# A change to a kernel

A Trainium2 kernel in Tile. Each change is traced through the code before it is run; then its result is given, and at the end why.

## The inputs

From the reference program:

~~~python
D_MODEL = 1024
BATCH = 1
SEQ = 512
DEPTH = 2
CHUNK = 64
RMS_EPS = 1e-6
DN_WIDTH = D_MODEL // 2
DN_DHEAD = 128
DN_HEADS = DN_WIDTH // DN_DHEAD
DN_CONV = 4
SA_WIDTH = D_MODEL // 4
SA_DHEAD = 64
SA_HEADS = SA_WIDTH // SA_DHEAD
SA_DKV = SA_DHEAD
IDX_HEADS = 4
IDX_DHEAD = 64
IDX_TOPK_MAX = 256
Q_BLOCK = 128
HG_WIDTH = D_MODEL // 4
HG_DHEAD = 64
HG_HEADS = HG_WIDTH // HG_DHEAD
D_MIX = DN_WIDTH + SA_WIDTH + HG_WIDTH
D_FF = 2816
FFN_CONV = 3
SPLIT_SIZES = (DN_WIDTH, DN_WIDTH, DN_WIDTH, DN_WIDTH, DN_HEADS, DN_HEADS,
               SA_WIDTH, SA_DKV, SA_DKV, IDX_HEADS * IDX_DHEAD, IDX_DHEAD, IDX_HEADS,
               HG_WIDTH, HG_WIDTH, HG_WIDTH, HG_WIDTH)
D_IN = sum(SPLIT_SIZES)
SPLIT_POINTS = tuple(int(p) for p in np.cumsum(SPLIT_SIZES)[:-1])
kernel_name = 'hybrid_parallel_heads_streaming_encoder'
_drawn_inputs = setup_inputs
def setup_inputs(seed: int = 0) -> dict:
    key = jax.random.key(seed)
    ks = jax.random.split(key, 16)
    f32 = jnp.float32
    nrm = lambda k, s: jax.random.normal(k, s, f32)
    x = nrm(ks[0], (BATCH, SEQ, D_MODEL))
    w_in = nrm(ks[1], (DEPTH, D_MODEL, D_IN)) * D_MODEL ** -0.5
    dn_conv = nrm(ks[2], (DEPTH, DN_CONV, 3 * DN_WIDTH)) * DN_CONV ** -0.5
    dn_a_log = jnp.log(jax.random.uniform(ks[3], (DEPTH, DN_HEADS), f32, 1.0, 16.0))
    dt = jnp.exp(jax.random.uniform(ks[4], (DEPTH, DN_HEADS), f32,
                                    math.log(1e-3), math.log(1e-1)))
    dn_dt_bias = dt + jnp.log(-jnp.expm1(-dt))
    dn_norm = 1.0 + 0.02 * nrm(ks[5], (DEPTH, DN_DHEAD))
    hg_lb = 0.1 * nrm(ks[6], (DEPTH, HG_WIDTH))
    hg_norm = 1.0 + 0.02 * nrm(ks[7], (DEPTH, HG_DHEAD))
    w_out = nrm(ks[8], (DEPTH, D_MIX, D_MODEL)) * D_MIX ** -0.5
    g_mix_pre = 1.0 + 0.02 * nrm(ks[9], (DEPTH, D_MODEL))
    g_mix_post = 1.0 + 0.02 * nrm(ks[10], (DEPTH, D_MODEL))
    g_ffn_pre = 1.0 + 0.02 * nrm(ks[11], (DEPTH, D_MODEL))
    g_ffn_post = 1.0 + 0.02 * nrm(ks[12], (DEPTH, D_MODEL))
    ffn_w_up = nrm(ks[13], (DEPTH, D_MODEL, 2 * D_FF)) * D_MODEL ** -0.5
    ffn_conv = nrm(ks[14], (DEPTH, FFN_CONV, 2 * D_FF)) * FFN_CONV ** -0.5
    ffn_w_down = nrm(ks[15], (DEPTH, D_FF, D_MODEL)) * D_FF ** -0.5
    return {'x': x, 'w_in': w_in, 'dn_conv': dn_conv, 'dn_a_log': dn_a_log,
            'dn_dt_bias': dn_dt_bias, 'dn_norm': dn_norm, 'hg_lb': hg_lb, 'hg_norm': hg_norm,
            'w_out': w_out, 'g_mix_pre': g_mix_pre, 'g_mix_post': g_mix_post,
            'g_ffn_pre': g_ffn_pre, 'g_ffn_post': g_ffn_post, 'ffn_w_up': ffn_w_up,
            'ffn_conv': ffn_conv, 'ffn_w_down': ffn_w_down}
def setup_inputs(seed=0):
    import zlib
    import numpy as np
    out = dict(_drawn_inputs(seed))
    spreads = {}
    factors = {'hg_lb': 8.0, 'hg_norm': 3.363, 'g_ffn_post': 2.98}
    for name, (base, spread) in spreads.items():
        noise = np.random.default_rng([zlib.crc32(name.encode()), seed]).standard_normal(out[name].shape)
        drawn = base * np.exp(spread * noise) if base else spread * noise
        out[name] = __import__('jax').numpy.asarray(drawn.astype(out[name].dtype))
    for name, factor in factors.items():
        out[name] = (out[name] * factor).astype(out[name].dtype)
    return out
~~~

## The kernel

This version passes the check below. Parts that the changes do not touch are left out, as marked.

~~~python
import math
from contextlib import ExitStack
from itertools import zip_longest
import concourse.bass as bass
import concourse.tile as tile
from concourse import mybir
from concourse._compat import with_exitstack
F32 = mybir.dt.float32
F32R = mybir.dt.float32r
U32 = mybir.dt.uint32
AF = mybir.ActivationFunctionType
OP = mybir.AluOpType
AX = mybir.AxisListType
PSUM = bass.MemoryType.PSUM
L = 2
T = 512
P = 128
NB = 4
D = 1024
KT = 8
NIN = 30
NFF = 22
NEG = -1.0e30
REPL = -3.0e38
EPS = 1e-6
FIRST = 3000
DSA_ORDER = "ddssdqssdssddssdsssddqddds"
POOL_TILES = (1, 2, 10, 11, 12, 13, 14, 15, 16, 17, 19, 29)
C_ID, C_ONES, C_TRI, C_MS, C_MI, C_B0, C_BD, C_HG, C_M16, C_E16, C_N = (
    0, 128, 256, 384, 512, 640, 768, 896, 1216, 1248, 1250)
HG_LEVELS = (16, 8, 4, 2, 1, 0)
@with_exitstack
def hybrid_encoder_kernel(ctx: ExitStack, tc: tile.TileContext, x, win, wout, wup, wdn, gall, gates,
                          dncw, ffcw, vecs, hglb, consts, out):
    nc = tc.nc
    V, S, G, PE, SP = nc.vector, nc.scalar, nc.gpsimd, nc.tensor, nc.sync
    small = ctx.enter_context(tc.tile_pool(name="small", bufs=1, reuse_waits="tile"))
    base = ctx.enter_context(tc.tile_pool(name="base", bufs=1, reuse_waits="tile"))
    ring = ctx.enter_context(tc.tile_pool(name="ring", bufs=2))
    ps = ctx.enter_context(tc.tile_pool(name="ps", bufs=2, space=PSUM))
    def first(n=1):
        return tc.high_priority(offset=n * FIRST)
    def bank(tag, bufs, name):
        return ps.tile([P, 512], F32, name=f"p_{name}", tag=tag, bufs=bufs)
# ... lines 45 to 47 left out
    ds = lambda name="ds": bank("ds", 2, name)
    po_ = lambda name="po": bank("po", 1, name)
    xd = [x[b * P:(b + 1) * P, :] for b in range(NB)]
    def load_x(pool, end=NB, start=0):
        xs = []
        for b in range(start, end):
            xb = pool.tile([P, D], F32, name="xb", tag="xb", bufs=NB)
            SP.dma_start(xb, xd[b])
            xs.append(xb)
        return xs
    def keep_x(b, xb):
        xd[b] = tc.dram_tile([P, D], F32, name="xd")
        SP.dma_start(xd[b], xb)
    cst = small.tile([P, C_N], F32, name="cst")
# ... lines 62 to 65 left out
    onesr = small.tile([P, P], F32R, name="onesr")
    epsc = small.tile([P, 1], F32, name="epsc")
    G.memset(epsc, EPS)
    def sm(shape, name, tag=None, bufs=4):
        return small.tile(shape, F32, name=name, tag=tag or name, bufs=bufs)
    lb = small.tile([P, 2, 2], F32, name="lb")
    oml = small.tile([P, 2, 2], F32, name="oml")
# ... lines 73 to 87 left out
    def rstd(dst, src, scale):
        S.activation(dst, src, AF.Ln, scale=scale, bias=epsc)
        S.activation(dst, dst, AF.Exp, scale=-0.5)
    def explog(after):
        tc.add_manual_dep(S.preload_act_table_set("natural_log_exp_and_others").ins, after.ins.name,
                          mybir.DependencyInfo(mybir.DependencyClass.NoSync, mybir.DependencyReason.DATA),
                          reason="table order")
    def gvec(pool, l, i):
        g = pool.tile([P, D], F32, name="g", tag="g", bufs=2)
        SP.dma_start(g, bass.AP(tensor=gall.tensor, offset=gall.offset + (l * 4 + i) * D,
                                ap=[[0, P], [1, D]]))
        return g
    def split(src, hi, lo, eng=V):
        S.activation(hi, src, AF.Copy)
        eng.tensor_tensor(lo, src, hi.bitcast(F32), op=OP.subtract)
    ahead = []
    def load(src):
        raw = ring.tile([P, D], F32, name="wraw", tag="wraw", bufs=2)
        SP.dma_start(raw, src)
        return raw
    def weight(src, extra=None, eng=V):
        raw = ahead.pop(0) if ahead else load(src)
        if extra is None:
            hi = [ring.tile([P, D], F32R, name="whi", tag="whi", bufs=2)]
            lo = [ring.tile([P, D], F32R, name="wlo", tag="wlo", bufs=2)]
        else:
            hi, lo = extra(), extra()
        n = D // len(hi)
        with first():
            for i, (h, w) in enumerate(zip(hi, lo)):
                split(raw[:, i * n:(i + 1) * n], h, w, eng)
        return hi, lo
    def piece(z, i, n):
        per = D // len(z) // n
        return z[i // per][:, i % per * n:(i % per + 1) * n]
    class Hidden:
        def __init__(self):
            self.hi = [base.tile([P, 4, T], F32R, name="hhi", tag="ht", bufs=4) for _ in range(2)]
            self.lo = [base.tile([P, 4, T], F32R, name="hlo", tag="ht", bufs=4) for _ in range(2)]
    def norm_block(pool, hid, b, xb, g, on_v=False):
        h = pool.tile([P, D], F32, name="hn", tag="hn", bufs=2)
        with first(2):
            both = sm([P, 2], "ss")
            ss, sh = both[:, 0:1], both[:, 1:2]
            for q, s in ((0, sh), (1, ss)):
                c = slice(q * T, (q + 1) * T)
                if on_v:
                    V.tensor_tensor_reduce(h[:, c], xb[:, c], xb[:, c], 1.0, 0.0, OP.mult, OP.add, s)
# ... lines 136 to 139 left out
            for q in range(2):
                c = slice(q * T, (q + 1) * T)
                V.scalar_tensor_tensor(h[:, c], xb[:, c], ss, g[:, c], op0=OP.mult, op1=OP.mult)
                p = ds('tp')
# ... lines 144 to 149 left out
    def mm3(out_, ah, al, bh, bl, start, stop):
        PE.matmul(out_, ah, bh, start=start, stop=False)
        PE.matmul(out_, ah, bl, start=False, stop=False)
        return PE.matmul(out_, al, bh, start=False, stop=stop)
    def project(hid, srcs, cols=((0, T),), eng=V, extra=None):
        ws = [weight(src, extra if i > 1 else None, eng) for i, src in enumerate(srcs)]
        accs = [dn() if i > 1 else mm() for i in range(len(srcs))]
        last = None
        for c0, c1 in cols:
            for (hv, lv), acc in zip(ws, accs):
                for k in range(KT):
                    last = mm3(acc[:, c0:c1], piece(hv, k, P), piece(lv, k, P), hid.hi[k // 4][:, k % 4, c0:c1],
                               hid.lo[k // 4][:, k % 4, c0:c1], k == 0, k == KT - 1)
        return accs, last
    def conv(dst, acc, w, taps):
        with first():
            S.activation(dst, acc, AF.Copy, scale=w[:, taps - 1:taps])
            for s in range(1, taps):
                V.scalar_tensor_tensor(dst[:, s:], acc[:, :T - s], w[:, taps - 1 - s:taps - s], dst[:, s:],
                                       op0=OP.mult, op1=OP.add)
    def down(pool, tiles, src, npair, banks, gp, finish, after, extra, tail):
        part = lambda name: pool[0].tile([P, T], F32, name=name, tag="y1", bufs=2)
        y0, ssa = [], []
        xs = load_x(pool[1])
        for half in range(2):
            acc = [None] * NB
            w = {}
            def block(b, j0, j1):
                if acc[b] is None:
                    acc[b] = banks[half][b]("dn")
                for j in range(j0, j1):
                    hi, lo = w[j]
                    for i in range(2):
                        k = 2 * j + i
                        th, tl = tiles(k)
                        bs = slice(b * P, (b + 1) * P)
                        first = PE.matmul(acc[b], th[:, bs], piece(hi, i, T), start=k == 0, stop=False)
                        if k == 0 and half == 0:
                            tc.add_manual_dep(first.ins, after.ins.name, mybir.DependencyInfo(
# ... lines 189 to 200 left out
            for b in range(NB):
# ... lines 202 to 204 left out
                if half == 0:
                    y = pool[0].tile([P, T], F32, name="y0", tag="y0", bufs=4)
# ... lines 207 to 209 left out
                else:
                    y1 = part("y1")
                    V.tensor_tensor(y1, acc[b], gp[:, T:], op=OP.mult)
                    with first(1):
                        V.tensor_tensor(s, s, ssa[b], op=OP.add)
                        rstd(s, s, 1.0 / D)
# ... lines 216 to 219 left out
    def mix_phase(l, hid):
        def alloc(pool, name, tag=None, bufs=1, n=T, dt=F32):
            return pool.tile([P, n], dt, name=name, tag=tag or name, bufs=bufs)
        with ExitStack() as outer:
            pool = outer.enter_context(tc.tile_pool(name="mix", bufs=1, reuse_waits="tile"))
            inner = outer.enter_context(ExitStack())
            dna = inner.enter_context(tc.tile_pool(name="dna", bufs=1, reuse_waits="tile"))
            late = inner.enter_context(ExitStack())
            dnp = late.enter_context(tc.tile_pool(name="dn", bufs=1, reuse_waits="tile"))
            tiny = lambda shape, name, bufs=2: pool.tile([P] + shape, F32, name=name, tag=name, bufs=bufs)
            cw = pool.tile([P, 12, 4], F32, name="cw")
            SP.dma_start(cw, dncw[l])
            vec = pool.tile([P, 2], F32, name="vec")
            SP.dma_start(vec, vecs[l])
            gb = pool.tile([P, 2, 4], F32, name="gb")
# ... lines 235 to 237 left out
            def proj(i):
                (acc,), last[0] = project(hid, [win[l, i]], eng=G if i in POOL_TILES else V)
                return acc
# ... lines 241 to 243 left out
            def gates_(g):
                zg[g] = alloc(pool, "zg", n=2 * T, bufs=3).rearrange("p (i t) -> p i t", i=2)
                for i in range(2):
                    a = proj((26, 28, 24)[g] + i)
                    with first():
                        S.activation(zg[g][:, i], a, AF.Copy)
                with first():
                    explog(S.activation(zg[g], zg[g], AF.Silu))
            def misc_proj(a):
                mf = alloc(pool, "mf", tag="hraw", bufs=6)
                with first():
                    S.activation(mf, a, AF.Copy)
                p = ds("misc")
                for b in range(NB):
                    PE.transpose(p[:, b * P:(b + 1) * P], mf[:, b * P:(b + 1) * P], ident)
                mt = alloc(pool, "mt")
                S.activation(mt, p, AF.Copy)
                return mt.rearrange("p (b c) -> p b c", b=NB)
            def dsa_stack(sp, i, a=None):
                a = proj(i) if a is None else a
                s0, s1 = [alloc(sp, "qs", bufs=6, dt=F32R) for _ in range(2)]
                lo = alloc(sp, "qlo", tag="rl", bufs=2, dt=F32R)
                with first():
                    S.activation(s0, a, AF.Copy)
                    S.activation(s1[64:128], a[64:128], AF.Copy)
                    V.tensor_tensor(lo, a, s0.bitcast(F32), op=OP.subtract)
                SP.dma_start(s1[0:64].bitcast(F32), lo[64:128].bitcast(F32))
                SP.dma_start(s0[64:128].bitcast(F32), lo[0:64].bitcast(F32))
                return [s0, s1]
            def dsa_keys(sp):
                a = proj(2)
                kh, kih, kl, kil = [alloc(sp, n, dt=F32R) for n in ("kh", "kih", "kl", "kil")]
                with first():
                    S.activation(kh, a, AF.Copy)
                    S.activation(kih[64:128], a[64:128], AF.Copy)
                    V.tensor_tensor(kl, a, kh.bitcast(F32), op=OP.subtract)
                SP.dma_start(kih[0:64].bitcast(F32), kih[64:128].bitcast(F32))
                for half in (slice(0, 64), slice(64, 128)):
                    SP.dma_start(kil[half].bitcast(F32), kl[64:128].bitcast(F32))
                SP.dma_start(kh[64:128].bitcast(F32), kh[0:64].bitcast(F32))
                SP.dma_start(kl[64:128].bitcast(F32), kl[0:64].bitcast(F32))
                return (kh, kl), (kih, kil)
            def stacked(a, s, cols, keys, n):
                PE.matmul(a[:, :n], s[:, cols], keys[0][:, :n], start=True, stop=False)
                PE.matmul(a[:, :n], s[:, cols], keys[1][:, :n], start=False, stop=True)
            def gate_cols(misc):
                wis = tiny([NB, 4], "wis", 1)
                V.tensor_scalar(wis, misc[:, :, 72:76], 1.0 / 16.0, None, op0=OP.mult)
                yy = tiny([2, NB, 4], "yy")
                V.tensor_tensor(yy[:, 0], misc[:, :, 68:72], gb[:, 1:2].to_broadcast([P, NB, 4]), op=OP.add)
                V.tensor_scalar(yy[:, 1], misc[:, :, 64:68], -1.0, None, op0=OP.mult)
                ee = tiny([2, NB, 4], "ee")
                V.scalar_tensor_tensor(ee, yy, -1.0, yy, op0=OP.mult, op1=OP.max)
# ... lines 297 to 312 left out
                pg = ds("gates")
                PE.matmul(pg[:, 0:16], tri, gg.rearrange("p b h -> p (b h)"), start=True, stop=True)
                PE.matmul(pg[:, 16:32], ones, gg.rearrange("p b h -> p (b h)"), start=True, stop=True)
                GG = tiny([2, NB, 4], "GG")
                V.tensor_copy(GG, pg[:, 0:32].rearrange("p (i b h) -> p i b h", i=2, b=NB))
# ... lines 318 to 323 left out
                return wis, beta, GG, gl, Gb, Gd
            def dsa_score(sp, b, qi, keys, wis, bias):
                n = (b + 1) * P
                qs = slice(b * P, (b + 1) * P)
                sc = alloc(sp, "sc", tag=f"sc{b}", n=n)
                for h in range(4):
                    yield
                    a = ds("score")
                    stacked(a, qi[h], qs, keys, n)
                    r = alloc(sp, "rl", bufs=2)
                    S.activation(r[:, :n], a[:, :n], AF.Relu)
                    if h == 0:
                        V.tensor_scalar(sc[:, :n], r[:, :n], wis[:, b, 0:1], None, op0=OP.mult)
                    else:
                        V.scalar_tensor_tensor(sc[:, :n], r[:, :n], wis[:, b, h:h + 1], sc[:, :n],
                                               op0=OP.mult, op1=OP.add)
                G.memset(sc[0:64, n - 64:n], NEG)
                bias[b] = sc[:, :n]
            def dsa_select(bias):
                for i in range(16):
                    m8 = tiny([8], "m8", 2)
                    V.max(m8, bias)
                    V.match_replace(bias, m8, bias, REPL)
                V.tensor_scalar(bias, bias, 0.9 * REPL, NEG, op0=OP.is_gt, op1=OP.mult)
            def dsa_attend(sp, b, qq, keys, misc, bias):
                n = (b + 1) * P
                qs = slice(b * P, (b + 1) * P)
                lgs = []
                mxs = tiny([4], "mxs")
                for h in range(4):
                    a = ds("logit")
                    stacked(a, qq[h], qs, keys, n)
                    lg = alloc(sp, "lg", bufs=4)
                    V.tensor_tensor_reduce(lg[:, :n], a[:, :n], bias, 1.0, -3.0e38, OP.add, OP.max, mxs[:, h:h + 1])
                    lgs.append(lg)
                V.tensor_scalar(mxs, mxs, -0.125, None, op0=OP.mult)
                sums = tiny([4], "sums")
                for h in range(4):
                    S.activation(lgs[h][:, :n], lgs[h][:, :n], AF.Exp, scale=0.125, bias=mxs[:, h:h + 1],
                                 accum_out=sums[:, h:h + 1])
                V.reciprocal(sums, sums)
                for h in range(4):
                    V.tensor_scalar(lgs[h][:, :n], lgs[h][:, :n], sums[:, h:h + 1], None, op0=OP.mult)
                    p = ds("pT")
                    for j in range(b + 1):
                        PE.transpose(p[:, j * P:(j + 1) * P], lgs[h][:, j * P:(j + 1) * P], ident)
                    S.activation(lgs[h][:, :n], p[:, :n], AF.Copy)
                po = po_("dsao")
                for j, h in ((j, 2 * i + r) for i in range(2) for j in range(b + 1) for r in range(2)):
                    PE.matmul(po[64 * (h % 2):64 * (h % 2) + 64, (h // 2) * P:(h // 2 + 1) * P],
                              misc[:, j, 0:64], lgs[h][:, j * P:(j + 1) * P], start=j == 0, stop=j == b)
                pv = po[:, :2 * P].rearrange("p (i t) -> p i t", i=2)
                S.activation(ob[:, :, qs], pv, AF.Copy)
            def dn_proj():
                ts = []
                for hp in range(2):
                    t = alloc(dna, "qkv", n=6 * T, bufs=2)
                    for i in range(6):
                        conv(t[:, i * T:(i + 1) * T], proj(6 + 6 * hp + i), cw[:, 6 * hp + i], 4)
                        if i == 5:
                            explog(S.activation(t, t, AF.Silu))
                            ts += [t[:, :3 * T], t[:, 3 * T:]]
                        yield ts
            def dn_all(ts, cols_):
                wis, beta, GG, gl, Gb, Gd = cols_
                NU = 16
                vu = lambda z: z.rearrange("p (u c) -> p u c", u=NU)
                t2 = lambda name: alloc(dnp, name, tag="t2", bufs=4)
                t4 = lambda name: alloc(dnp, name, n=2 * T, tag="t4", bufs=2)
                z = t2("z16")
                Z = vu(z)
                for q in range(4):
                    s = slice(32 * q, 32 * q + 32)
                    G.tensor_copy(Z[s], ident[s, s].unsqueeze(1).to_broadcast([32, NU, 32]))
                ln = t2("ln")
                G.memset(ln[:, 256:512], 0.0)
                G.memset(ln[:, 256:512:17], 1.0)
                T64 = vu(alloc(dnp, "T64", n=2 * T)[0:64])
                G.memset(T64, 0.0)
                Mt = vu(alloc(dnp, "Mt", n=4 * T))
                U = Mt
                AT = [ts[h][:, 2 * T:].rearrange("p (n c) -> p n c", n=4) for h in range(4)]
                bvt, kdt = vu(alloc(dnp, "bv", n=4 * T)), vu(alloc(dnp, "kd", n=4 * T))
                qk = [(ts[h][:, T:2 * T], ts[h][:, :T]) for h in range(4)]
                nek, bsl, El = [], [], []
                def stats(h):
                    (q_, k_), vv = qk[h], ts[h][:, 2 * T:]
                    us = slice(4 * h, 4 * h + 4)
                    n4 = lambda z: z.rearrange("p (n c) -> p n c", n=4)
                    junk = alloc(dnp, "junk", n=P, bufs=2)
                    cols = tiny([2, 4], "cols")
                    bs, ek, ne = tiny([4], "bs", 4), tiny([2, 4], "ek"), tiny([4], "ne", 4)
                    pts = []
                    for i, x_ in enumerate((k_, q_)):
                        pt = dn("kqT")
                        for n in range(4):
                            PE.transpose(pt[:, n * P:(n + 1) * P], x_[:, n * P:(n + 1) * P], ident)
                        ssq = tiny([4], "ssq", 4)
                        for n in range(4):
# ... lines 423 to 425 left out
                        if i == 0:
# ... lines 427 to 430 left out
                            V.tensor_scalar(ne, ek[:, 0], -1.0, None, op0=OP.mult)
                            V.tensor_tensor(kdt[:, us], n4(pt), ek[:, 1].unsqueeze(2).to_broadcast([P, 4, P]),
                                            op=OP.mult)
                    pr = dn("rows")
# ... lines 435 to 439 left out
                    E = t4("E")
                    SP.dma_start(E, bass.AP(tensor=dr.tensor, offset=dr.offset, ap=[[0, P], [1, 8 * P]]))
                    ptv = dn("vT")
                    for n in range(4):
                        PE.transpose(ptv[:, n * P:(n + 1) * P], vv[:, n * P:(n + 1) * P], ident)
                    V.tensor_tensor(bvt[:, us], n4(ptv), beta[:, :, h].unsqueeze(2).to_broadcast([P, 4, P]), op=OP.mult)
                    nek.append(ne)
                    bsl.append(bs)
                    El.append(E)
                def decays(h):
                    (q_, k_), E, bs = qk[h], El[h], bsl[h]
                    us = slice(4 * h, 4 * h + 4)
                    Ev = E.rearrange("p (i n c) -> p i n c", i=2, n=4)
                    eq = t2("eq")
                    for i, m in ((0, C_MS), (1, C_MI)):
# ... lines 455 to 458 left out
                        for n in range(4):
                            S.activation(Ev[:, i, n], Ev[:, i, n], AF.Exp, bias=bs[:, n:n + 1])
                    for i, x_ in enumerate((k_, q_)):
                        pk = dn("kk" if i == 0 else "qk")
                        for n in range(4):
                            ns = slice(n * P, (n + 1) * P)
                            PE.matmul(pk[:, ns], k_[:, ns], x_[:, ns], start=True, stop=True)
                        pv = pk.rearrange("p (n c) -> p n c", n=4)
                        if i == 0:
# ... lines 468 to 478 left out
                for j in range(8):
                    js = slice(16 * j, 16 * j + 16)
                    SP.dma_start(d1[:, j].rearrange("u r c -> r u c"), Mt[js, :, js])
                Lm = ln[:, 0:256].rearrange("p (r c) -> p r c", r=16)
# ... lines 483 to 508 left out
                for g in range(2):
                    pa = dn("l16")
                    for u in range(8):
                        for q in range(4):
                            s = slice(32 * q, 32 * q + 32)
                            PE.matmul(u8(pa, 32)[s, u], Mt[s, 8 * g + u, s], Tc[s, 8 * g + u], start=True, stop=True)
                    V.copy_predicated(ug(Z, g), cst[:, C_M16:C_M16 + 32].bitcast(U32).unsqueeze(1).to_broadcast(
                        [P, 8, 32]), u8(pa, 32))
                for g in range(2):
                    pa = dn("l16")
                    for u in range(8):
                        for q in range(4):
                            s = slice(32 * q, 32 * q + 32)
                            PE.matmul(u8(pa, 32)[s, u], Z[s, 8 * g + u], Uc[s, 8 * g + u], start=True, stop=True)
                    S.activation(ug(Ub, g), u8(pa, 32), AF.Copy)
                    V.transpose(tt_[:, 256 * g:256 * g + 256], uc_[:, 256 * g:256 * g + 256])
                for q in range(4):
                    s = slice(32 * q, 32 * q + 32)
                    S.activation(U[s, :, s], Ub[s], AF.Copy)
                for q in range(2):
                    s = slice(32 * q, 32 * q + 32)
                    V.tensor_copy(T64[s, :, s], Tb[s])
                nv = t2("nv")
                nvt = vu(nv)
                for g in range(2):
                    pa = dn("l32")
                    for i in range(2):
                        s1, s2 = slice(64 * i, 64 * i + 32), slice(64 * i + 32, 64 * i + 64)
                        for u in range(8):
                            PE.matmul(u8(pa, 32)[s2, u], Mt[s1, 8 * g + u, s2], Tb[s1, 8 * g + u],
                                      start=True, stop=True)
                        if i == 0:
                            S.activation(ug(nvt, g)[s2], u8(pa, 32)[s2], AF.Copy)
                        else:
                            V.tensor_copy(ug(nvt, g)[s2], u8(pa, 32)[s2])
                for g in range(2):
                    pa = dn("l32")
                    for i in range(2):
                        s1, s2 = slice(64 * i, 64 * i + 32), slice(64 * i + 32, 64 * i + 64)
                        for u in range(8):
                            if i == 0:
                                PE.matmul(u8(pa, 32)[s2, u], Ub[s2, 8 * g + u], nvt[s2, 8 * g + u],
                                          start=True, stop=True)
                            PE.matmul(u8(pa, 32)[s1, u], nvt[s2, 8 * g + u], Ub[s2, 8 * g + u], start=True, stop=True)
                        if i == 0:
                            V.tensor_copy(ug(T64, g)[s2, :, 0:32], u8(pa, 32)[s2])
                        S.activation(ug(U, g)[s1, :, s2], u8(pa, 32)[s1], AF.Copy)
                lo_, hi_ = slice(0, 64), slice(64, 128)
                n6 = t4("n6")
                for g in range(2):
                    pa = dn("l64")
                    for u in range(8):
                        PE.matmul(pa[hi_, 64 * u:64 * u + 64], Mt[lo_, 8 * g + u, hi_], T64[:, 8 * g + u],
                                  start=True, stop=True)
                    S.activation(n6[hi_, g * T:(g + 1) * T], pa[hi_], AF.Copy)
                for g in range(2):
                    pa = dn("l64")
                    for u in range(8):
                        PE.matmul(pa[lo_, 64 * u:64 * u + 64], vu(n6)[hi_, 8 * g + u], U[hi_, 8 * g + u, hi_],
                                  start=True, stop=True)
                    S.activation(U[lo_, 8 * g:8 * g + 8, hi_], pa[lo_].rearrange("p (u c) -> p u c", u=8), AF.Copy)
                Sst = [None, None]
                hs_ = lambda z, h: z[:, h * P:(h + 1) * P]
                for n in range(4):
                    ns = slice(n * P, (n + 1) * P)
                    Sn = [None, None]
                    po = do("dno")
                    ubs = []
                    for g in range(2):
                        hh = (2 * g, 2 * g + 1)
                        if n > 0:
                            pa = dn("kS")
                            for h in hh:
                                PE.matmul(hs_(pa, h % 2), qk[h][1][:, ns], hs_(Sst[g], h % 2), start=True, stop=True)
                            for h in hh:
                                X = bvt[:, 4 * h + n]
                                V.scalar_tensor_tensor(X, hs_(pa, h % 2), nek[h][:, n:n + 1], X,
                                                       op0=OP.mult, op1=OP.add)
                    for g in range(2):
                        hh = (2 * g, 2 * g + 1)
                        pu = dn("u")
                        for h in hh:
                            PE.matmul(hs_(pu, h % 2), U[:, 4 * h + n], bvt[:, 4 * h + n], start=True, stop=True)
                        ub = alloc(dnp, "ub", n=2 * P, bufs=2)
                        ubs.append(ub)
                        S.activation(ub, pu[:, :2 * P], AF.Copy)
                    if n < 3:
                        for g in range(2):
                            hh = (2 * g, 2 * g + 1)
                            pa = dn("S")
                            for h in hh:
                                PE.matmul(hs_(pa, h % 2), kdt[:, 4 * h + n], hs_(ubs[g], h % 2), start=True, stop=True)
                            Sn[g] = alloc(dnp, "Sst", n=2 * P, bufs=4)
                            if n == 0:
                                V.tensor_copy(Sn[g], pa[:, :2 * P])
                            else:
                                for h in hh:
                                    V.scalar_tensor_tensor(hs_(Sn[g], h % 2), hs_(Sst[g], h % 2), gl[:, n, h:h + 1],
                                                           hs_(pa, h % 2), op0=OP.mult, op1=OP.add)
                    for h in range(4):
                        PE.matmul(hs_(po, h), hs_(ubs[h // 2], h % 2), AT[h][:, n], start=True, stop=n == 0)
                        if n > 0:
                            PE.matmul(hs_(po, h), hs_(Sst[h // 2], h % 2), qk[h][0][:, ns], start=False, stop=True)
                    sq = t2("sq")
                    S.activation(sq, po, AF.Square)
                    pn = dn("dnn")
                    sh, sl = [alloc(dnp, "sr", tag="t2", bufs=4, dt=F32R) for _ in range(2)]
                    split(sq, sh, sl)
                    PE.matmul(pn, onesr, sh, start=True, stop=False)
                    PE.matmul(pn, onesr, sl, start=False, stop=True)
                    rstd(sq, pn, 1.0 / P)
                    for h in range(4):
                        V.tensor_tensor(AT[h][:, n], hs_(po, h), hs_(sq, h), op=OP.mult)
                    Sst = Sn
                return AT
            def hg_proj(t):
                raw = []
                for i in range(3):
                    r = alloc(pool, "hraw", bufs=6)
                    a = proj(18 + 3 * t + i)
                    with first():
                        S.activation(r, a, AF.Copy)
                    raw.append(r)
                return raw
            def hg_tile(sp, t, ops):
                q_, B, vt = ops
                own = lambda name, n=T, bufs=1: alloc(sp, name, tag=f"{name}{t}", n=n, bufs=bufs)
                A = own("hA", 2 * T).rearrange("p (u c) -> p u c", u=8)
                G.memset(A, 0.0)
                khs = [own(f"hkh{i}") for i in range(2)]
                qhs = [own(f"hqh{i}") for i in range(2)]
                for z in khs + qhs:
                    G.memset(z, 0.0)
                qhs = [z.rearrange("p (n h c) -> p n h c", n=4, h=2) for z in qhs]
                Ah = A.rearrange("p (n h) c -> p h n c", h=2)
                z = own("hX")
                V.tensor_scalar(z, q_, -1.0, 87.0, op0=OP.mult, op1=OP.min)
                V.tensor_scalar(B, B, -1.0, 87.0, op0=OP.mult, op1=OP.min)
                for y in (z, B):
                    S.activation(y, y, AF.Exp)
                    S.activation(y, y, AF.Ln, bias=1.0)
                    S.activation(y, y, AF.Exp, scale=-1.0)
                V.tensor_tensor(q_, z, q_, op=OP.mult)
                if l > 0:
                    V.tensor_scalar(B, B, oml[:, l, t:t + 1], lb[:, l, t:t + 1], op0=OP.mult, op1=OP.add)
                k_ = own("hk")
                V.tensor_scalar(k_, B, -1.0, 1.0, op0=OP.mult, op1=OP.add)
                S.activation(B, B, AF.Ln)
                for n in range(4):
                    Bn = B[:, n * P:(n + 1) * P]
                    V.tensor_tensor_scan(Bn, ones, Bn, 0.0, OP.mult, OP.add)
                p = ds("hvT")
                for n in range(4):
                    PE.transpose(p[:, n * P:(n + 1) * P], vt[:, n * P:(n + 1) * P], ident)
                S.activation(vt, p, AF.Copy)
                yield
                uc = lambda z, c: z[:, :8 * c].rearrange("p (u c) -> p u c", u=8)
                v4 = lambda z, m: z.rearrange("p (b i c) -> p b i c", i=2, c=m)
                def level(m, i):
                    X, kh, qh = own("hX"), khs[i % 2], qhs[i % 2]
                    nb = T // (2 * m)
                    half = lambda z: z.rearrange("p (b c) -> p b c", c=m)
                    xk, xq = half(X[:, :T // 2]), half(X[:, T // 2:])
                    Bm, km, qm = v4(B, m), v4(k_, m), v4(q_, m)
                    if m == 1:
                        kh = k_
                        V.tensor_tensor(xq, Bm[:, :, 1], Bm[:, :, 0], op=OP.subtract)
                        S.activation(X[:, T // 2:], X[:, T // 2:], AF.Exp)
                    else:
                        ref = Bm[:, :, 0, m - 1:m].to_broadcast([P, nb, m])
                        V.tensor_tensor(xk, ref, Bm[:, :, 0], op=OP.subtract)
                        V.tensor_tensor(xq, Bm[:, :, 1], ref, op=OP.subtract)
                        S.activation(X, X, AF.Exp)
                        V.tensor_tensor(v4(kh, m)[:, :, 0], km[:, :, 0], xk, op=OP.mult)
                    n4 = lambda z: z.rearrange("p (n b) c -> p n b c", n=4)
                    for h in range(2):
                        hs = slice(64 * h, 64 * h + 64)
                        V.tensor_tensor(qh[hs, :, h].rearrange("p n (b c) -> p n b c", c=m),
                                        n4(qm[hs, :, 1]), n4(xq[hs]), op=OP.mult)
                    return kh, qh
                kh, qh = level(64, 0)
                pa = ds("h64")
                for n in range(4):
                    PE.matmul(pa[0:64, n * P:n * P + P], kh[:, n * P:n * P + 64], qh[:, n], start=True, stop=True)
                S.activation(A[0:64, :, 64:128], uc(pa, 64)[0:64], AF.Copy)
                yield
                kh, qh = level(32, 1)
                pa = ds("h32")
                for i in range(2):
                    s1, s2 = slice(64 * i, 64 * i + 32), slice(64 * i + 32, 64 * i + 64)
                    for n in range(4):
                        PE.matmul(pa[s1, 64 * n:64 * n + 64], kh[:, n * P + 64 * i:n * P + 64 * i + 32],
                                  qh[:, n, :, 32 * i:32 * i + 32], start=True, stop=True)
                    S.activation(A[s1, :, s2], uc(pa, 32)[s1], AF.Copy)
                yield
                for li, m in enumerate(HG_LEVELS):
                    if m == 0:
                        X = own("hX")
                        G.tensor_tensor(X, q_, k_, op=OP.mult)
                        pa = ds("hlo")
                        for n in range(4):
                            PE.matmul(pa[:, 2 * n:2 * n + 2], X[:, n * P:n * P + P], bd64[:, 0:P:64],
                                      start=True, stop=True)
                        V.copy_predicated(A, ident.bitcast(U32).unsqueeze(1).to_broadcast([P, 8, P]),
                                          pa[:, :8].unsqueeze(2).to_broadcast([P, 8, P]))
                        yield
                        continue
                    kh, qh = level(m, li)
                    mk = cst[:, C_HG + 64 * li:C_HG + 64 * li + 64].bitcast(U32).unsqueeze(1).to_broadcast([P, 8, 64])
                    pa = ds("hlo")
                    for n in range(4):
                        ns = slice(n * P, n * P + P)
                        PE.matmul(pa[:, ns], kh[:, ns], qh[:, n], start=True, stop=True)
                    s4 = lambda z: z.rearrange("p u (b c) -> p u b c", c=m)
                    V.copy_predicated(A.rearrange("p u (b i c) -> p u b i c", i=2, c=m)[:, :, :, 1],
                                      s4(mk), s4(uc(pa, 64)))
                    yield
                X = own("hX")
                Bv = B.rearrange("p (n c) -> p n c", n=4)
                Xv = X.rearrange("p (n c) -> p n c", n=4)
                G.tensor_tensor(Xv, Bv[:, :, P - 1:P].to_broadcast([P, 4, P]), Bv, op=OP.subtract)
                S.activation(X, X, AF.Exp)
                V.tensor_tensor(X, k_, X, op=OP.mult)
                p = ds("hkT")
                for n in range(3):
                    PE.transpose(p[:, n * P:(n + 1) * P], X[:, n * P:(n + 1) * P], ident)
                kd, qd = khs[:2]
                S.activation(kd[:, :3 * P], p[:, :3 * P], AF.Copy)
                glh = tiny([4], "glh")
                S.activation(glh, Bv[:, :, P - 1], AF.Exp)
                S.activation(B, B, AF.Exp)
                V.tensor_tensor(qd, q_, B, op=OP.mult)
                yield
                pa = ds("hS")
                st = own("hst", 192)
                for n in range(3):
                    for h in range(2):
                        hs = slice(64 * h, 64 * h + 64)
                        PE.matmul(pa[hs, 64 * n:64 * n + 64], kd[:, n * P + 64 * h:n * P + 64 * h + 64],
                                  vt[:, n * P + 64 * h:n * P + 64 * h + 64], start=True, stop=True)
                V.tensor_copy(st[:, 0:64], pa[:, 0:64])
                for n in range(1, 3):
                    V.scalar_tensor_tensor(st[:, 64 * n:64 * n + 64], st[:, 64 * n - 64:64 * n], glh[:, n:n + 1],
                                           pa[:, 64 * n:64 * n + 64], op0=OP.mult, op1=OP.add)
                yield
                po = po_("ho")
                for n in range(4):
                    for h in range(2):
                        PE.matmul(po[64 * h:64 * h + 64, n * P:(n + 1) * P],
                                  vt[:, n * P + 64 * h:n * P + 64 * h + 64], A[:, 2 * n + h],
                                  start=n == 0, stop=False)
                for n in range(1, 4):
                    for h in range(2):
                        hs = slice(64 * h, 64 * h + 64)
                        PE.matmul(po[hs, n * P:(n + 1) * P], st[hs, 64 * n - 64:64 * n], qd[hs, n * P:(n + 1) * P],
                                  start=False, stop=n == 3)
                sq = own("hX")
                S.activation(sq, po, AF.Square)
                pn = ds("hn")
                PE.matmul(pn, bd64, sq, start=True, stop=True)
                rstd(sq, pn, 1.0 / 64.0)
                V.tensor_tensor(sq, po, sq, op=OP.mult)
                V.scalar_tensor_tensor(zg[2][:, t], sq, vec[:, 1:2], zg[2][:, t], op0=OP.mult, op1=OP.mult)
            (am, a0), _ = project(hid, [win[l, i] for i in (3, 0)], COLS2)
            misc = misc_proj(am)
            if l == 0:
                SP.dma_start(cst[:, C_ONES:], consts[:, C_ONES:])
                load_lower_bounds()
                S.activation(onesr, ones, AF.Copy)
            cols_ = gate_cols(misc)
            with tc.tile_pool(name="dsa", bufs=1, reuse_waits="tile") as sp:
                qi = dsa_stack(sp, 0, a0) + dsa_stack(sp, 1)
# ... lines 781 to 797 left out
                for b in (0, 2, 3, 1):
                    dsa_attend(sp, b, qq, keys, misc, bias[b])
            late.close()
            fin = inner.enter_context(tc.tile_pool(name="fin", bufs=1, reuse_waits="tile"))
            gp, gn = gvec(fin, l, 1), gvec(fin, l, 2)
            def o_split(k):
                hi, lo = alloc(fin, "oh", bufs=8, dt=F32R), alloc(fin, "ol", bufs=8, dt=F32R)
                split((ob if k in (4, 5) else zg[min(k // 2, 2)])[:, k % 2], hi, lo)
                o_tiles[k] = (hi, lo)
            for k in (4, 5):
                o_split(k)
            with tc.tile_pool(name="hg", bufs=1, reuse_waits="tile") as sp:
# ... lines 810 to 823 left out
            fin2 = inner.enter_context(tc.tile_pool(name="fin2", bufs=1, reuse_waits="tile"))
            order = (4, 5, 0, 1, 2, 3, 6, 7)
            hid2 = Hidden()
            def finish(b, xb):
                norm_block(fin2, hid2, b, xb, gn)
                keep_x(b, xb)
            spare = []
            def extra():
                if not spare:
                    w = alloc(dna, "qkv", n=6 * T, bufs=2, dt=F32R)
                    spare.extend(w[:, i * D:(i + 1) * D] for i in range(3))
                return [spare.pop()]
# ... lines 836 to 838 left out
    def ffn(l, hid, pool, extra):
        cw = pool.tile([P, 2 * P], F32, name="fcw", tag="fcw", bufs=1)[:, :6 * NFF].rearrange("p (j s) -> p j s", s=3)
        SP.dma_start(cw, ffcw[l])
        act, accs, last = [], [], None
        for j in range(NFF):
            up = pool.tile([P, 2 * T], F32, name="u", tag="u", bufs=2)
# ... lines 845 to 853 left out
            hi = pool.tile([P, T], F32R, name="ah", tag="act", bufs=2 * NFF)
            lo = pool.tile([P, T], F32R, name="al", tag="act", bufs=2 * NFF)
# ... lines 856 to 861 left out
    with tc.tile_pool(name="start", bufs=1, reuse_waits="tile") as pool:
# ... lines 863 to 870 left out
    for l in range(L):
        hid = mix_phase(l, hid)
        with tc.tile_pool(name="ffn", bufs=1, reuse_waits="tile") as pool:
            extra = lambda: [pool.tile([P, T], F32R, name="fw", tag="act", bufs=2 * NFF) for _ in range(2)]
# ... lines 875 to 879 left out
                def finish(b, xb):
                    norm_block(pool, hid2, b, xb, gn)
                    keep_x(b, xb)
            else:
                def finish(b, xb):
                    for q in range(2):
                        SP.dma_start(out[b * P:(b + 1) * P, q * T:(q + 1) * T], xb[:, q * T:(q + 1) * T])
            down((pool, pool), tiles, wdn[l], NFF // 2, ((dn, dn, do, po_), (mm, mm, dn, dn)), gp, finish, last, extra, 5)
        hid = hid2
def _constants():
# ... lines 890 to 899 left out
    k[:, C_BD:C_BD + 128] = p // 64 == c // 64
    for i, m in enumerate(HG_LEVELS[:-1]):
        e = np.arange(64)[None, :]
        e = e // m * 2 * m + m + e % m
# ... lines 904 to 909 left out
def _column_order():
    import numpy as np
    r = lambda a, n: list(range(a, a + n))
    o = r(2440, 256) + r(2312, 64) + r(2696, 64) + r(2376, 64) + r(2048, 8) + r(2760, 4) + [-1] * 52 + r(2056, 256)
    for h in range(4):
        o += r(512 + 128 * h, 128) + r(128 * h, 128) + r(1024 + 128 * h, 128)
    for t in range(2):
        o += r(2764 + 128 * t, 128) + r(3020 + 128 * t, 128) + r(3276 + 128 * t, 128)
    o += r(3532, 256) + r(1536, 512)
    return np.array(o)
def kernel(x, w_in, dn_conv, dn_a_log, dn_dt_bias, dn_norm, hg_lb, hg_norm, w_out, g_mix_pre, g_mix_post,
# ... lines 921 to 952 left out
    aps = [nc.dram_tensor(f"in_{n}_dram", v.shape, mybir.dt.from_np(v.dtype), kind="ExternalInput").ap()
           for n, v in ins.items()]
    aps.append(nc.dram_tensor("out_0_dram", (T, D), F32, kind="ExternalOutput").ap())
    with tile.TileContext(nc) as tc:
        hybrid_encoder_kernel(tc, *aps)
    r = run_bass_kernel_spmd(nc, [{f"in_{n}_dram": v for n, v in ins.items()}], core_ids=[0])
    return r.results[0]["out_0_dram"].reshape(1, T, D)
~~~

## The check

Each version is built for the chip and then run in the instruction-level simulator with its race detector on. The run must end, and the outputs must be finite and agree with the reference within bounds. A version can fail by a data race, a semaphore race, a deadlock, NaN or inf, wrong values, a read of memory that it has not written, or a refusal by the build. The simulator fills memory that was never written with NaN and refuses most reads of bytes that still belong to an earlier tile. Tile gives a tile its slot at its first write; tiles of one tag take their slots in the order in which the code first writes them, while other ready work may be reordered; a deadlock over slots is found when the kernel is built.

## Change 1, to the kernel above

~~~diff
--- before.py
+++ after.py
@@ -636,10 +636,10 @@
                 A = own("hA", 2 * T).rearrange("p (u c) -> p u c", u=8)
                 G.memset(A, 0.0)
                 khs = [own(f"hkh{i}") for i in range(2)]
-                qhs = [own(f"hqh{i}") for i in range(2)]
-                for z in khs + qhs:
+                qhs = [own(f"hqh{i}", T // 2).rearrange("p (n c) -> p n c", n=4) for i in range(2)]
+                hss = (slice(0, 64), slice(64, 128))
+                for z in khs:
                     G.memset(z, 0.0)
-                qhs = [z.rearrange("p (n h c) -> p n h c", n=4, h=2) for z in qhs]
                 Ah = A.rearrange("p (n h) c -> p h n c", h=2)
                 z = own("hX")
                 V.tensor_scalar(z, q_, -1.0, 87.0, op0=OP.mult, op1=OP.min)
@@ -681,15 +681,14 @@
                         S.activation(X, X, AF.Exp)
                         V.tensor_tensor(v4(kh, m)[:, :, 0], km[:, :, 0], xk, op=OP.mult)
                     n4 = lambda z: z.rearrange("p (n b) c -> p n b c", n=4)
-                    for h in range(2):
-                        hs = slice(64 * h, 64 * h + 64)
-                        V.tensor_tensor(qh[hs, :, h].rearrange("p n (b c) -> p n b c", c=m),
-                                        n4(qm[hs, :, 1]), n4(xq[hs]), op=OP.mult)
+                    V.tensor_tensor(qh.rearrange("p n (b c) -> p n b c", c=m), n4(qm[:, :, 1]), n4(xq), op=OP.mult)
                     return kh, qh
                 kh, qh = level(64, 0)
                 pa = ds("h64")
                 for n in range(4):
-                    PE.matmul(pa[0:64, n * P:n * P + P], kh[:, n * P:n * P + 64], qh[:, n], start=True, stop=True)
+                    for h, hs in enumerate(hss):
+                        PE.matmul(pa[0:64, n * P + 64 * h:n * P + 64 * h + 64], kh[hs, n * P:n * P + 64], qh[hs, n],
+                                  start=True, stop=True)
                 S.activation(A[0:64, :, 64:128], uc(pa, 64)[0:64], AF.Copy)
                 yield
                 kh, qh = level(32, 1)
@@ -697,8 +696,10 @@
                 for i in range(2):
                     s1, s2 = slice(64 * i, 64 * i + 32), slice(64 * i + 32, 64 * i + 64)
                     for n in range(4):
-                        PE.matmul(pa[s1, 64 * n:64 * n + 64], kh[:, n * P + 64 * i:n * P + 64 * i + 32],
-                                  qh[:, n, :, 32 * i:32 * i + 32], start=True, stop=True)
+                        for h, hs in enumerate(hss):
+                            PE.matmul(pa[s1, 64 * n + 32 * h:64 * n + 32 * h + 32],
+                                      kh[hs, n * P + 64 * i:n * P + 64 * i + 32], qh[hs, n, 32 * i:32 * i + 32],
+                                      start=True, stop=True)
                     S.activation(A[s1, :, s2], uc(pa, 32)[s1], AF.Copy)
                 yield
                 for li, m in enumerate(HG_LEVELS):
@@ -718,7 +719,9 @@
                     pa = ds("hlo")
                     for n in range(4):
                         ns = slice(n * P, n * P + P)
-                        PE.matmul(pa[:, ns], kh[:, ns], qh[:, n], start=True, stop=True)
+                        for h, hs in enumerate(hss):
+                            PE.matmul(pa[:, n * P + 64 * h:n * P + 64 * h + 64], kh[hs, ns], qh[hs, n],
+                                      start=True, stop=True)
                     s4 = lambda z: z.rearrange("p u (b c) -> p u b c", c=m)
                     V.copy_predicated(A.rearrange("p u (b i c) -> p u b i c", i=2, c=m)[:, :, :, 1],
                                       s4(mk), s4(uc(pa, 64)))
~~~

### Trace

1. Hunks in order.
 - Hunk 1: tags `hqh0{t}` and `hqh1{t}` shrink from 512 to 256 fp32 per partition and are viewed as `[P, 4, 64]`. Their memset goes, and `hss` is new. `khs` keeps its memset.
 - Hunk 2: in `level`, two half-partition multiplies become one 128-partition multiply into `qh`.
 - Hunk 3 (`h64`): 4 matmuls with K=128, N=128 become 8 with K=64, N=64, into one `ds` bank.
 - Hunk 4 (`h32`): 8 matmuls with N=64 become 16 with K=64, N=32, into one `ds` bank.
 - Hunk 5 (`hlo`): 4 matmuls with N=128 become 8 with K=64, M=128, N=64, into one `ds` bank.
 - No semaphore, pool or tag count changes.

2. Hunk 1, shapes. `own = lambda name, n=T, bufs=1` takes `T // 2` as `n`, so the tile is `[P, 256]`, and the rearrangement with n=4 leaves c=64. Growth is negative, so space is no concern. `kd, qd = khs[:2]` later takes only `khs`, which keep 512 columns, so `qd` with `qd[hs, n * P:(n + 1) * P]` still fits. Nothing printed after `level` uses `qhs` in its old four-axis form.

3. Hunk 1, the removed memset. Is any byte of `qh` read before it is written? In `level(64, 0)`, `nb` = 512/128 = 4. `qm` is `v4(q_, 64)` = `[P, 4, 2, 64]`, and `qm[:, :, 1]` is `[P, 4, 64]`. `n4` gives `[P, 4, 1, 64]`. `xq` is `[P, 4, 64]`, which becomes the same shape, and the output `qh.rearrange("p n (b c) -> p n b c", c=64)` is `[P, 4, 1, 64]`. All 256 columns on all 128 partitions are written.
 At m=8, `nb`=32 and every view is `[P, 4, 8, 8]`. At m=1 it is `[P, 4, 64, 1]`. The whole tile is written at every level, so the memset is not needed for initialization.

4. `kh` contents. `v4(kh, m)[:, :, 0]` writes only the even halves, and the odd halves hold the memset zeros or an earlier level's values, as before. For `h64`, `kh[hs, n * P:n * P + 64]` is the even half just written. For `h32`, `n * P + 64 * i` to `+32` is an even block of 32, also written. For `hlo` all 128 columns are read, and `khs` was zeroed. At m=1 `kh = k_` is full. No read is uninitialized.

5. Hunk 2 legality. The multiply is VectorE, with both inputs and the output in SBUF and starting at partition 0. The two inputs share a start quadrant, so the hang rule in the Trainium skill's VectorE page is not touched. The operands have at most partition plus three free axes.

6. Values, `h64`. The old `qh[:, n]` was `[P, 2, 64]` with head 0's values only on partitions 0-63 and head 1's only on 64-127, so contracting over 128 partitions gave column block h from head h alone. The new code contracts `kh[hs]` with `qh[hs, n]` over 64 partitions into columns `n * P + 64 * h` to `+64`. The sums are equal. For n=0 the columns are 0:64 and 64:128; for n=3 they are 384:448 and 448:512. That is 512 fp32, exactly one bank.

7. Values, `h32` and `hlo`. In `h32`, i=0, n=0 writes `pa[0:32, 0:32]` and `pa[0:32, 32:64]`; i=1, n=3 writes `pa[64:96, 192:224]` and `pa[64:96, 224:256]`. This matches `uc(pa, 32)`, which reads 256 columns as u=8. In `hlo`, u = 2n+h has 64 columns, matching `uc(pa, 64)`. The arithmetic is unchanged.

8. Accumulation flags. Every new matmul has `start=True, stop=True`. The second clears the written bits over the bank and the quadrants it writes, but the data of the first stays and nothing later accumulates onto it. So interleaved starts do no harm here.

9. PE placement. Are two neighbouring matmuls now in different row tiles while sharing a bank? In `h64`, the h=0 matmul takes its operands from SBUF partitions 0:64, the row tile at 0. The h=1 matmul takes them from 64:128, the row tile at 64. Both write `pa[0:64, ...]`: the same bank, the same quadrants 0 and 1, disjoint columns.
 The Trainium skill's PSUM page says different row tiles cannot access the same PSUM bank at the same time and that software must synchronize them. It reports two writes from different row tiles of one tiling mode into one bank × quadrant as raising `PSUM_COLLISION`, with wrong data at small widths. The column split does not help, because the rule goes by bank × quadrant and not by address.

10. Does anything order them? The pair is issued back to back on TensorE. The TensorE page says matmuls of different row groups run concurrently, starting about 4 ns apart, and each streams 64 columns, far longer than 4 ns. In-order start and end does not separate the streams. Tile gives two TensorE instructions queue order only, which suffices except across row tiles, and its remedy is a separate PSUM tile per row tile. Here there is a single `pa = ds("h64")`, and no manual dependency or wait lies between the two. The suspicion stands.

11. The same pattern elsewhere. In `h32` with i=0, rows 0:64 and rows 64:128 both write `pa[0:32]`; with i=1 both write `pa[64:96]`. In `hlo`, both write all four quadrants of one bank, at m = 16, 8, 4, 2 and 1. The pattern recurs at every level, for both t and both layers.

12. Comparison with printed row-tiled matmuls. In `l16`, row slice `s` writes quadrant `s`. In the first `l32`, rows 0:32 write 32:64 and rows 64:96 write 96:128; in the second, rows 32:64 write 0:64 and rows 96:128 write 64:96. In `ho`, `st[hs...]` writes `po[hs, ...]`. In each of these, distinct partial row tiles land in distinct quadrants. The full-K matmuls in `ho` use all the rows, so they are not disjoint row tiles beside the partial ones. The old zero-padded `qhs` likewise kept K=128. The new code is therefore the first printed place where disjoint row tiles meet in one quadrant.

13. Readers. `S.activation(A[0:64, :, 64:128], ...)` and the `copy_predicated` calls depend on both writes of `pa` through Tile's tracking, so no fresh cross-engine hazard appears. `h` and `hs` set by the new loops are local and are set again by later loops before use. Slot lifetimes of `hX` and `hkh` are unchanged.

14. Weighing. Shapes, initialization, values and space hold. The one fault is the unordered pair of TensorE writes from row tiles 0 and 64 into one bank and the same quadrants, met first at `h64` with n=0. Its two matmuls are neighbours in program order with no wait between them, so it should arise on essentially every schedule. The race detector is expected to report a PSUM bank conflict there. The remaining chance of a pass is that the detector treats TensorE queue order as enough.

Verdict before the run: it fails with a data race (chance of passing: 9 in 100).

### Result

The version failed with a data race.

~~~text
PsumBankConflict: PSUM bank conflict (core 0): PE WRITE(p_h64_2629) and the earlier PE WRITE(p_h64_2629) both use PSUM bank 0, partitions 0-31, and nothing orders them: the earlier instruction is PE instruction #1152 and engine PE is only synchronized with PE instructions through #1121. PSUM collision: two Tensor Engine matmuls from different row tiles (stationary operands at SBUF partitions 0 and 64, tiling mode 64x64) write the same PSUM bank quadrant (partitions 0-63 and 0-63) without ordering. The PE array runs different row tiles of one tiling mode concurrently; on trn2 this is NRT error 1004 (PSUM_COLLISION) at 4 or more fp32 columns per matmul and silently wrong sums at 1-2 columns.
Prior Instruction I-2630 :  PE Matmult wait:S[DVE_49]>=359 out=[dt.float32@p_h64_2629_set:[[512, 64], [1, 64]]] in=[dt.float32@hqh0_2565_set:[[256, 64], [1, 64]], dt.float32@hkh0_2563_set:[[512, 64], [1, 64]]] start_tensor_calc=True stop_tensor_calc=True tile_size=(64, 64) tile_position=(0, 0) 
Current Instruction I-2631 :  PE Matmult out=[dt.float32@p_h64_2629_set+64:[[512, 64], [1, 64]]] in=[dt.float32@hqh0_2565_set+16384:[[256, 64], [1, 64]], dt.float32@hkh0_2563_set+32768:[[512, 64], [1, 64]]] start_tensor_calc=True stop_tensor_calc=True tile_size=(64, 64) tile_position=(64, 0) 
~~~

## Trying a fix

Steps 9 to 11 found this: I-2630 and I-2631 are the `h64` pair for n=0, at tile positions (0, 0) and (64, 0), both writing `p_h64_2629` in bank 0. Each row tile needs its own `ds` bank, likewise in `h32` and `hlo`.

~~~diff
--- before.py
+++ after.py
@@ -663,5 +663,5 @@
                 S.activation(vt, p, AF.Copy)
                 yield
-                uc = lambda z, c: z[:, :8 * c].rearrange("p (u c) -> p u c", u=8)
+                uc = lambda z, c: z[:, :4 * c].rearrange("p (n c) -> p n c", n=4)
                 v4 = lambda z, m: z.rearrange("p (b i c) -> p b i c", i=2, c=m)
                 def level(m, i):
@@ -685,21 +685,23 @@
                     return kh, qh
                 kh, qh = level(64, 0)
-                pa = ds("h64")
+                pas = [ds("h64") for _ in range(2)]
                 for n in range(4):
                     for h, hs in enumerate(hss):
-                        PE.matmul(pa[0:64, n * P + 64 * h:n * P + 64 * h + 64], kh[hs, n * P:n * P + 64], qh[hs, n],
+                        PE.matmul(pas[h][0:64, 64 * n:64 * n + 64], kh[hs, n * P:n * P + 64], qh[hs, n],
                                   start=True, stop=True)
-                S.activation(A[0:64, :, 64:128], uc(pa, 64)[0:64], AF.Copy)
+                for h in range(2):
+                    S.activation(Ah[0:64, h, :, 64:128], uc(pas[h], 64)[0:64], AF.Copy)
                 yield
                 kh, qh = level(32, 1)
-                pa = ds("h32")
+                pas = [ds("h32") for _ in range(2)]
                 for i in range(2):
                     s1, s2 = slice(64 * i, 64 * i + 32), slice(64 * i + 32, 64 * i + 64)
                     for n in range(4):
                         for h, hs in enumerate(hss):
-                            PE.matmul(pa[s1, 64 * n + 32 * h:64 * n + 32 * h + 32],
+                            PE.matmul(pas[h][s1, 32 * n:32 * n + 32],
                                       kh[hs, n * P + 64 * i:n * P + 64 * i + 32], qh[hs, n, 32 * i:32 * i + 32],
                                       start=True, stop=True)
-                    S.activation(A[s1, :, s2], uc(pa, 32)[s1], AF.Copy)
+                    for h in range(2):
+                        S.activation(Ah[s1, h, :, s2], uc(pas[h], 32)[s1], AF.Copy)
                 yield
                 for li, m in enumerate(HG_LEVELS):
@@ -716,14 +718,15 @@
                         continue
                     kh, qh = level(m, li)
-                    mk = cst[:, C_HG + 64 * li:C_HG + 64 * li + 64].bitcast(U32).unsqueeze(1).to_broadcast([P, 8, 64])
-                    pa = ds("hlo")
+                    mk = cst[:, C_HG + 64 * li:C_HG + 64 * li + 64].bitcast(U32).unsqueeze(1).to_broadcast([P, 4, 64])
+                    pas = [ds("hlo") for _ in range(2)]
                     for n in range(4):
                         ns = slice(n * P, n * P + P)
                         for h, hs in enumerate(hss):
-                            PE.matmul(pa[:, n * P + 64 * h:n * P + 64 * h + 64], kh[hs, ns], qh[hs, n],
+                            PE.matmul(pas[h][:, 64 * n:64 * n + 64], kh[hs, ns], qh[hs, n],
                                       start=True, stop=True)
                     s4 = lambda z: z.rearrange("p u (b c) -> p u b c", c=m)
-                    V.copy_predicated(A.rearrange("p u (b i c) -> p u b i c", i=2, c=m)[:, :, :, 1],
-                                      s4(mk), s4(uc(pa, 64)))
+                    for h in range(2):
+                        V.copy_predicated(Ah[:, h].rearrange("p n (b i c) -> p n b i c", i=2, c=m)[:, :, :, 1],
+                                          s4(mk), s4(uc(pas[h], 64)))
                     yield
                 X = own("hX")
~~~

Each head's matmuls now fill one `ds` bank from one row tile, and `Ah[:, h]` takes its four 64- or 32-column blocks. When a bank is reused, its last reader orders the new writes. Both `ds` slots are held at once, but every level reads them before it yields, so a slot deadlock would need a left-out user holding one across a yield. Views keep at most three free axes. The strided `Ah` views are the smaller risk. Chance of passing: 88 in 100.

The patched version passed the check.

The run confirms that two `ds` banks per level leave no conflict, no slot deadlock and right values; the patched version was not run on a chip. It cures the fault and keeps the half-size `qhs` and the single multiply. Each changed level now takes both `ds` slots where it took one, and in one pass of `hg_tile` the eight reads of `pa` at these levels become sixteen reads of `pas`. No run tested one hunk alone.

## Why change 1 failed

The rule is in the PSUM page of the Trainium skill: software has to order two TensorE writes from different row tiles of one tiling mode into one bank × quadrant. Before the change, zeros in `qhs` kept the heads apart, so each matmul contracted all 128 partitions and no partial row tiles met. A chip would be harmed too: the writes are 64 or 32 columns wide, and error 1004 is given from 4 columns up.

The trace in hindsight. Steps 9 and 10 decided it: step 9 found the shared bank and quadrants, and step 10 found only queue order between the neighbouring matmuls.

The result settles the doubt left in step 14: the detector does not accept TensorE queue order across row tiles of one tiling mode. The further conflicts of step 11, in `h32` and `hlo`, are of the same form, but the failing run stopped at the first. The patched version separates the banks there as well, so no run shows them reported. Steps 9 and 10 rest on printed lines; the calls of `hg_tile` behind "for both t" in step 11 and the definition of `u8` used in step 12 are left out.

The pass also bears out step 3: `qh` needs no memset, since the patched version still has none.

To carry over. When matmuls contract only part of the 128 partitions, as after a zero-padded K=128 matmul is split into K=64 halves starting at SBUF partitions 0 and 64, check that no two different row tiles of one tiling mode write the same PSUM bank × quadrant without a wait or an explicit drain between them; disjoint columns and TensorE issue order do not separate them.
